# A change to a kernel

A Trainium2 kernel in raw Bass. Each change is traced through the code before it is run; then its result is given, and at the end why.

## The inputs

From the reference program:

~~~python
D_MODEL = 1024
BATCH = 1
SEQ = 256
DEPTH = 2
N_MIXERS = 2
RET_QK_DIM = 256
RET_HEADS = D_MODEL // RET_QK_DIM
RET_V_DIM = 2 * RET_QK_DIM
RET_QK = RET_HEADS * RET_QK_DIM
RET_V = RET_HEADS * RET_V_DIM
RET_CHUNK = 128
ROPE_BASE = 10000.0
DILATED_PAIRS = ((128, 1), (512, 4), (2048, 16))
ATT_GROUPS = 3
ATT_HEAD_DIM = 64
ATT_HEADS = D_MODEL // ATT_HEAD_DIM
ATT_GROUP_W = ATT_HEADS * ATT_HEAD_DIM
BAND_BLOCK = 128
NUM_BUCKETS = 32
MAX_DISTANCE = 2048
D_FF = ((8 * D_MODEL + 3 * 256 - 1) // (3 * 256)) * 256
DEEPNORM_ALPHA = (2 * DEPTH) ** 0.25
DEEPNORM_BETA = (8 * DEPTH) ** -0.25
LN_EPS = 1e-5
GN_EPS = 1e-5
D_MIX = D_MODEL
ATT_HEADS_2 = 8
ATT_HD = 64
D_ATT = ATT_HEADS_2 * ATT_HD
D_CONV = 256
CONV_GROUPS = 4
CONV_K = 31
D_RNN = 256
RNN_BLOCKS = 4
RNN_BD = D_RNN // RNN_BLOCKS
RNN_CONV_K = 4
RG_C = 8.0
Q_BLOCK = 128
EPS = 1e-6
Q0, Q1 = 0, D_ATT
K0, K1 = Q1, Q1 + D_ATT
V0, V1 = K1, K1 + D_ATT
F0, F1 = V1, V1 + ATT_HEADS_2
R0, R1 = C1, C1 + D_RNN
def setup_inputs(seed=0):
    out = dict(first_inputs(seed))
    for name, value in second_inputs(seed + 1).items():
        if name != "x":
            out[name + "_2"] = value
    return out
def setup_inputs(seed=0):
    import zlib
    import numpy as np
    out = dict(_drawn_inputs(seed))
    spreads = {}
    factors = {'rel_bias': 2.99,
     'norm1_g_2': 4.299,
     'conv_dw_b_2': 11.632,
     'conv_ln_g_2': 42.876,
     'conv_ln_b_2': 44.051,
     'rg_conv_b_2': 2.8,
     'rg_b_r_2': 24.07,
     'rg_b_i_2': 8.0,
     'norm2_g_2': 29.693,
     'final_g_2': 35.296}
    for name, (base, spread) in spreads.items():
        noise = np.random.default_rng([zlib.crc32(name.encode()), seed]).standard_normal(out[name].shape)
        drawn = base * np.exp(spread * noise) if base else spread * noise
        out[name] = __import__('jax').numpy.asarray(drawn.astype(out[name].dtype))
    for name, factor in factors.items():
        out[name] = (out[name] * factor).astype(out[name].dtype)
    return out
~~~

## The kernel

This version passes the check below. Parts that the changes do not touch are left out, as marked.

~~~python
from contextlib import ExitStack
import numpy as np
import concourse.bass as bass
from concourse import mybir
F32 = mybir.dt.float32
F32R = mybir.dt.float32r
U32 = mybir.dt.uint32
ACT = mybir.ActivationFunctionType
ALU = mybir.AluOpType
AX = mybir.AxisListType.X
P = 128
T = 256
D = 1024
DB = D // P
# ... lines 15 to 36 left out
RET_V, RET_QK, RET_G, RET_O = 16, 16, 32, 48
FFN_TILES = 6 * FU
ATT_TILES = 80
B2_TILES = 21 + 8 + 16 + 128 + 128
U_PICK, U_FREE = 56, 62
U_STEPS, U_LATE = 64, 66
START = {"ret": 0, "ffn0": 64, "att": 64 + FFN_TILES, "ffn1": 64 + FFN_TILES + ATT_TILES}
START["b0"] = START["ffn1"] + FFN_TILES
START["b1"] = START["b0"] + B2_TILES
TILES = START["b1"] + B2_TILES
EV = {"ret": 0, "ffn0": 32, "att": 32 + 4 * FU, "ffn1": 32 + 4 * FU + 48}
EV["b0"] = EV["ffn1"] + 4 * FU
# ... lines 49 to 52 left out
PAIR = {"ret": 0, "ffn0": 8, "ffn1": 8 + FU, "b0": 8 + 2 * FU, "b1": 8 + 2 * FU + 64}
# ... lines 54 to 62 left out
def build(nc, stream, x_in, consts, ret_c, att_c, vecs, rg_w, keys, scratch, out):
    with ExitStack() as ctx:
        def sb(name, cols, dt=F32):
            return ctx.enter_context(nc.sbuf_tensor(name, [P, *cols], dt))
        def sem(name):
            return ctx.enter_context(nc.semaphore(name))
        arena = sb("arena", [32768])
        xr = sb("xr", [NC_T, D])
# ... lines 71 to 102 left out
        zc, squares = ar(0, NC_T, D), ar(2048, D)
        ln_rows = ar(3072, 2, D)
# ... lines 105 to 110 left out
        norm_rows = nc.dram_tensor("norm_rows", (104, P), F32, kind="Internal").ap()
# ... lines 112 to 117 left out
        aq, ak, av = ar(8192, 24, T), ar(14336, 24, T), ar(20480, NC_T, G3 * D)
# ... lines 119 to 140 left out
        bd = ar(21632, 2, 2, P)
# ... lines 142 to 144 left out
        pq, pk = ar(8192, 16, T), ar(12288, 2, H2, P)
# ... lines 146 to 153 left out
        at_cand = pick_part(1152 + 4 * CANDS, 3, 2, 16)
        hot_out = [t[:, 0:2, :].rearrange("p h (a b) -> p h a b", a=16) for t in (mh, ml)]
        hot = [t.bitcast(F32) for t in hot_out]
        ee, ge = pick_part(0, 2, NC_T * H2, 16), pick_part(512, NC_T * H2, 16)
        tv, tf, ti = pick_part(768, 2, 2, 16), pick_part(832, 2, 2, 16), pick_part(896, 2, 2, 16).bitcast(U32)
        sv, ci = pick_part(960, 2, 16), pick_part(992, 2, 16).bitcast(U32)
        cr, crf = pick_part(1024, 2, 2, 16).bitcast(U32), pick_part(1088, 2, 2, 16)
        ci_cr = pick_part(992, 3, 2, 16).bitcast(U32)
        gd = pick_part(2176, 2, NC_T * H2)
        e1T, e2T, gT = (pickT[:, m, :] for m in range(3))
        oh = [t.rearrange("p a (b n) -> p (a b) n", b=2) for t in (mh, ml)]
        gated = [pick_part(512 * n, 4, P) for n in range(3)]
        raw_hid = [pick_part(1536 + T * n, T) for n in range(2)]
        hid = ar(0, NK, T)
        o_rows = ar(8192, NC_T, D)
        raw_ready = [sem(f"raw_ready{i}") for i in range(4)]
        w_hi, w_lo, mm_done, evac = sem("w_hi"), sem("w_lo"), sem("mm_done"), sem("evac")
        m_hi, m_lo = sem("m_hi"), sem("m_lo")
        const_in, vec_in, x_in_s, retc_in, attc_in = sem("const_in"), sem("vectors_in"), sem("x_in"), sem("retc_in"), sem("attc_in")
        x_turned, x_hi, x_lo = sem("x_turned"), sem("x_hi"), sem("x_lo")
        v_rows = [sem(f"value_rows{c}") for c in range(NC_T)]
        dve_step, act_step = sem("dve_step"), sem("act_step")
        n_acc0, n_row, n_mu, n_zc, n_std, n_by, n_turned, n_hi, n_lo, n_up = (
            sem(f"norm_{s}") for s in "first_chunk residual mean centred std diagonal turned "
            "hi lo updated".split())
        rows_in_vec, rows_copied, rows_stored, ln_in = (
            sem(f"norm_rows_{s}") for s in "turned copied stored loaded".split())
        rope_mm, rope_done = sem("rope_mm"), sem("rope_done")
        r_s, r_sd, r_y, r_yg, r_sq, r_var, r_std, r_out = (
            sem(f"ret_{s}") for s in "scores decayed y gated squares var std out".split())
        f_mid = sem("ffn_mid")
        silu_done, q_scaled = sem("silu_of_sums_done"), sem("att_queries_scaled")
        b_vec, b_vecc, b_store = sem("bias_vec"), sem("bias_vec_copied"), sem("bias_stored")
        b_in = [sem(f"bias_in{n}") for n in range(4)]
        a_shared, a_s1 = sem("att_scores_bank_shared"), sem("att_scores1")
        a_s, a_b, a_m1, a_m, a_e, a_p, a_t, a_tc, a_o, a_oc, a_hi, a_lo = (
            sem(f"att_{s}") for s in "scores biased max1 max exp probs turned turned_copied out out_copied hi lo".split())
        z_done, cum_done = sem("forget_z"), sem("forget_cum")
# ... lines 192 to 204 stand in the diff
        g_put, g_late = sem("peer_gates_put"), sem("peer_late_weighted")
        o_ready, o_stored = sem("out_ready"), sem("out_stored")
        block = ctx.enter_context(nc.Block())
        NORMS = [("ln", "acc", V_LNG, V_LNB), ("ln", "acc", V_LNG + 8, V_LNB + 8),
                 ("ln", "acc", V_LNG + 16, V_LNB + 16), ("ln", "acc", V_LNG + 24, V_LNB + 24),
                 ("rms", None, V_N1, None), ("rms", "acc", V_N2, None),
                 ("rms", "acc", V_N1 + 8, None), ("rms", "acc", V_N2 + 8, None),
                 ("rms", "acc", V_FIN, None)]
        split_before = [8 * sum(j not in (3, 8) for j in range(k)) for k in range(10)]
        ln_before = [sum(m == "ln" for m, *_ in NORMS[:k]) for k in range(10)]
        acc_before = [sum(src == "acc" for _, src, _, _ in NORMS[:k]) for k in range(10)]
        row_before = [2 * sum(src is not None for _, src, _, _ in NORMS[:k]) for k in range(10)]
        def acc_tiles(k):
            return [START["ffn0"], START["att"], START["ffn1"], START["b0"], 0,
                    START["b0"] + 29, START["b1"], START["b1"] + 29, TILES][k]
        @block.sync
        def _(sp):
            def load(slot, g):
                sp.dma_start(raw[:, slot, :], stream[bass.ds(g, 1), :, :].rearrange("a p n -> p (a n)")) \
                    .then_inc(raw_ready[slot], 16)
            def rows_behind(b):
                n = b - START["att"]
                if 14 <= n < 30 and (n - 14) % 4 < 3:
                    h, g = divmod((n - 14) // 4 * 3 + (n - 14) % 4, 3)
                elif 37 <= n < 73:
                    h, g = 4 + (n - 37) // 3, (n - 37) % 3
                else:
                    return
                if h == 0 and g == 0:
                    sp.wait_ge(b_store, 16)
                    sp.wait_ge(n_up, 4)
                if h >= 4:
                    sp.wait_ge(a_b, h - 3)
                sp.dma_start(bs[:, h % 4, g, :], bass.AP(
                    scratch.tensor, (g * AH + h) * 384, [[1, P], [1, T]])).then_inc(b_in[h % 4], 16)
            def one_by_one(first, sources):
                for b, g in enumerate(sources, first):
                    sp.wait_ge(mm_done, b - 3)
                    load(b % 4, g)
                    rows_behind(b)
            def in_order(first, end):
                a, z = (first + 3) // 4, end // 4
                one_by_one(first, range(first, 4 * a))
                with sp.Fori(a, z) as i:
                    for s in range(4):
                        sp.wait_ge(mm_done, i * 4 + (s - 3))
                        load(s, i * 4 + s)
                one_by_one(4 * z, range(4 * z, end))
            def in_parts(first, parts):
                for b, (g, part) in enumerate(parts, first):
                    if b >= 4:
                        sp.wait_ge(mm_done, b - 3)
                    elif b == 2:
                        sp.wait_ge(x_in_s, 16)
                    sp.dma_start(raw[:, b % 4, :].rearrange("p (m n) -> p m n", m=4),
                                 stream[bass.ds(g, 4), :, 2 * P * part:2 * P * (part + 1)].rearrange("m p n -> p m n")) \
                        .then_inc(raw_ready[b % 4], 16)
                    rows_behind(b)
            def value_parts(g, count):
                return [(g + j // 4 * 4, j % 4) for j in range(count)]
            def out_parts(g, order):
                return [(g + 4 * h, part) for part in order for h in range(2)]
            in_parts(0, value_parts(RET_V, 16))
            one_by_one(RET_QK, range(16))
            in_order(RET_G, START["att"])
            def att_pair(p):
                return [START["att"] + 24 * (i % 2) + 8 * (i // 2) + p for i in range(6)]
            one_by_one(START["att"], att_pair(0))
            in_parts(START["att"] + 6, value_parts(START["att"] + 48, 24))
            for p in range(1, DB):
                one_by_one(START["att"] + 24 + 6 * p, att_pair(p))
            in_parts(START["att"] + 72, [(START["att"] + 72 + 4 * h, part) for part, h in ATT_OUT])
            in_order(START["ffn1"], START["b0"])
            for name, end in (("b0", START["b1"]), ("b1", TILES)):
                g = START[name]
                one_by_one(g, [g + j for j in B_FIRST])
                in_parts(g + 7, value_parts(g + B_VALUES, 4))
                one_by_one(g + 11, [g + j for j in B_REST])
                in_parts(g + 21, out_parts(g + 21, B_PARTS))
                in_order(g + 29, end)
        @block.gpsimd
        def _(pool):
            pool.dma_start(xr[:, :, :], x_in.rearrange("(c p) d -> p c d", p=P)).then_inc(x_in_s, 16)
# ... lines 288 to 304 stand in the diff
            pool.wait_ge(n_up, 4)
# ... lines 306 to 317 stand in the diff
                pool.wait_ge(o_ready, c + 1)
                pool.dma_start(out[c * P:(c + 1) * P, :], o_rows[:, c, :]).then_inc(o_stored, 16)
            pool.wait_ge(o_stored, 32)
        @block.scalar
        def _(act):
            A = nc.scalar.activation
            steps = [0]
            def link(ins):
                steps[0] = steps[0] + 1
                ins.then_inc(act_step, 1)
                act.wait_ge(act_step, steps[0])
            def hi(b, i=None, body=0):
                if i is None and b >= TILES:
                    return
                n = 0 if i is None else i
                act.wait_ge(raw_ready[b % 4], 16 * (b // 4 + 1) + n * (4 * body))
                if b >= 4:
                    act.wait_ge(mm_done, (b - 3) + n * body)
                A(wh[b % 4][:, :, :], raw[:, b % 4, :].rearrange("p (a b) -> p a b", a=DB), ACT.Copy) \
                    .then_inc(w_hi, 1)
            def evacuate(g, e, dst, func=ACT.Copy, i=None, body=0, ebody=0, scale=1.0, bias=None,
                         src=None, rows=P, back=False):
                n = 0 if i is None else i
                act.wait_ge(mm_done, g + 1 + n * body)
                src = ps_t[0:rows, e % 2, 0:T] if src is None else src
                if back:
                    src = src.rearrange("p (c t) -> p c t", c=NC_T)[:, :, ::-1]
                    dst = dst.rearrange("p (c t) -> p c t", c=NC_T)
                kw = {} if bias is None else {"bias": bias}
                A(dst, src, func, scale=scale, **kw).then_inc(evac, 1)
            def run(g0, e0, count, dst, **kw):
                func = kw.get("func", ACT.Copy)
                with act.Fori(0, count // 4) as i:
                    if func != ACT.Copy:
                        A(unused, ones[:, 0:1], func)
                    for j in range(4):
                        hi(g0 + j + 2, i, 4)
                        evacuate(g0 + j, e0 + j, dst(i * 4 + j), i=i, body=4, **kw)
            def silu_of_sum(e, n, dst, i=None, body=0):
                act.wait_ge(evac, e + 1 + (0 if i is None else i * body))
                A(dst, sums[:, n % 2, :], ACT.Silu).then_inc(silu_done, 1)
            def values(g0, n0, count, dst):
                for m in range(count):
                    hi(g0 + m + 2)
                    if m % 4 == 3:
                        n = m // 4
                        act.wait_ge(mm_done, g0 + m + 1)
                        A(dst[:, 0, 512 * n:512 * (n + 1)], ps_a[:, 2 * ((n0 + n) % 2), :], ACT.Copy) \
                            .then_inc(v_rows[0], 1)
            def one(ap, n):
                return ap[:, bass.ds(n, 1), :].rearrange("p a b -> p (a b)")
            def pair_hi(src, u, i=None, step=0, tile=0, body=0):
                n = 0 if i is None else i
                if tile:
                    act.wait_ge(mm_done, tile + n * body)
                s = 2 * (u % 2)
                A(mh[:, s:s + 2, :], src, ACT.Copy).then_inc(m_hi, 1)
            def norm(k, nxt=None):
# ... lines 376 to 378 left out
                for c in range(NC_T):
                    if kind == "ln":
                        act.wait_ge(n_mu, 2 * ln_before[k] + c + 1)
                    elif source is None:
                        act.wait_ge(n_up, 2 * ln_before[k - 1] + c + 1)
# ... lines 384 to 387 left out
                    A(nst[:, c, 3:4], nst[:, c, 2:3], ACT.Sqrt, bias=vec[:, eps:eps + 1], scale=1.0 / D) \
                        .then_inc(n_std, 1)
                    if nxt is not None:
# ... lines 391 to 409 left out
            for m in range(16):
                hi(m + 2)
                if m % 4 == 3:
                    h = m // 4
                    v = vt[:, 0, RV * h:RV * (h + 1)]
                    act.wait_ge(mm_done, m + 1)
# ... lines 416 to 431 left out
            for n in range(16):
                hi(RET_G + n + 2)
# ... lines 434 to 450 left out
            norm(0, START["ffn0"])
            def ffn(k):
                name = f"ffn{k}"
                g0, e0, u0 = START[name], EV[name], PAIR[name]
# ... lines 455 to 459 left out
                def pair(u, tile, i=None):
                    n = 0 if i is None else i
# ... lines 462 to 474 left out
            norm(1, START["att"])
            g0, e0 = START["att"], EV["att"]
# ... lines 477 to 551 left out
            norm(2, START["ffn1"])
            ffn(1)
            norm(3)
            norm(4, START["b0"])
            for k in range(2):
                g0, e0 = START[f"b{k}"], EV[f"b{k}"]
# ... lines 558 to 584 left out
                for p in range(27):
# ... lines 586 to 608 left out
                    elif p == 10:
                        act.wait_ge(mm_done, g0 + 11)
# ... lines 611 to 646 left out
                def keys_scored(j):
                    for c in range(NC_T):
                        act.wait_ge(p_s, 8 * k + 2 * j + c + 1)
                        A(sc[:, 8 * c + 2 * j:8 * c + 2 * j + 2, :, :],
                          ps_a[:, (2 * j + c) % 4, :].rearrange("p (a b c) -> p a b c", a=2, b=2), ACT.Copy) \
                            .then_inc(p_sc, 1)
# ... lines 653 to 665 left out
                act.wait_ge(pick_step, 8 * PICK_STEPS * (k + 1))
                A(ge, ge, ACT.Exp).then_inc(p_exp, 1)
# ... lines 668 to 670 left out
                act.wait_ge(p_t, k + 1)
                for c in range(NC_T):
                    A(pickT[:, 0:3, c * P:(c + 1) * P], ps_x[:, c, 0:384].rearrange("p (a b) -> p a b", a=3),
                      ACT.Copy).then_inc(p_tc, 1)
# ... lines 675 to 686 left out
                def late_hidden(n):
                    g, m, known = gu + U_FREE + n, U_FREE + n, min(4 * n, T)
                    act.wait_ge(mm_done, g + 1)
# ... lines 690 to 697 left out
                def put_gates(n):
                    first = U_FREE + n + 1
                    act.wait_ge(g_mm, U_STEPS * k + n + 1)
                    A(hid[:, first:NK, 4 * n:4 * n + 4],
                      ps_a[:, n % 4, :].rearrange("p (t m) -> p m t", t=4)[:, first:NK, :], ACT.Copy).then_inc(g_put, 1)
                act.wait_ge(p_tc, 2 * (k + 1))
# ... lines 704 to 717 left out
                with act.Fori(0, 31) as i:
                    for j in range(4):
                        hi(gv + j + 2, i, 4)
                        if j % 2:
                            u = j // 2 + 2
                            pair_hi(hid[:, bass.ds(i * 4 + 2 * u, 2), :], u0 + u, i, 2, gv + j + 1, 4)
                for j in range(124, 126):
                    hi(gv + j + 2)
                norm(6 + 2 * k, START["b1"] if k == 0 else None)
        @block.vector
        def _(dve):
            V = nc.vector
            steps = [0]
            def link(ins, wait=True):
                steps[0] = steps[0] + 1
                ins.then_inc(dve_step, 1)
                if wait:
                    dve.wait_ge(dve_step, steps[0])
            def lo(b, i=None, body=0):
                if i is None and b >= TILES:
                    return
                n = 0 if i is None else i
                dve.wait_ge(w_hi, b + 1 + n * body)
                V.tensor_tensor(wl[b % 4][:, :, :], raw[:, b % 4, :].rearrange("p (a b) -> p a b", a=DB),
                                wh[b % 4][:, :, :].bitcast(F32), ALU.subtract).then_inc(w_lo, 1)
            def sum_halves(g, e, dst, i=None, body=0):
                dve.wait_ge(mm_done, g + 1 + (0 if i is None else i * body))
                V.tensor_reduce(dst, ps_t[:, e % 2, :].rearrange("p (a t) -> p t a", a=2), AX, ALU.add).then_inc(evac, 1)
            def pair_lo(src, u, i=None, step=0):
                n = 0 if i is None else i
                dve.wait_ge(m_hi, u + 1 + n * step)
                s = 2 * (u % 2)
                V.tensor_tensor(ml[:, s:s + 2, :], src, mh[:, s:s + 2, :].bitcast(F32), ALU.subtract) \
                    .then_inc(m_lo, 1)
            def residual(k, c):
                ln = NORMS[k][0] == "ln"
                total = {"accum_out": nst[:, c, 0:1]} if ln else {}
                return V.scalar_tensor_tensor(out=xr_halves[:, c, :, :], in0=xr_halves[:, c, :, :],
                                              scalar=ALPHA if ln else 1.0, in1=acc_rows[:, c, :, :],
                                              op0=ALU.mult, op1=ALU.add, **total)
            def norm(k, nxt=None, first_sum=None):
                kind, source, gain, bias = NORMS[k]
                ln, split = kind == "ln", k not in (3, 8)
                def chunk_row(c):
                    if source == "acc":
                        if c == 0:
                            dve.wait_ge(n_acc0, acc_before[k] + 1)
                        else:
                            dve.wait_ge(mm_done, acc_tiles(k))
                        residual(k, c).then_inc(n_row, 1)
                    if ln:
                        dve.wait_ge(n_row, row_before[k] + c + 1)
# ... lines 770 to 776 stand in the diff
                def scaled(c):
                    dve.wait_ge(n_std, 2 * k + c + 1)
                    link(V.reciprocal(nst[:, c, 4:5], nst[:, c, 3:4]))
                    if split:
                        V.tensor_scalar(by_rstd[:, c, :], ident, nst[:, c, 4:5], None, ALU.mult).then_inc(n_by, 1)
                def updated(c):
                    V.scalar_tensor_tensor(out=xr[:, c, :], in0=zc[:, c, :], scalar=nst[:, c, 4:5],
                                           in1=ln_rows[:, 1, :], op0=ALU.mult, op1=ALU.add).then_inc(n_up, 1)
                chunk_row(0)
                if ln:
                    centred(0)
                chunk_row(1)
                scaled(0)
# ... lines 790 to 796 stand in the diff
                    centred(1)
                elif split:
                    lo(nxt)
                scaled(1)
                if k == 3:
                    updated(1)
                elif k == 8:
                    V.scalar_tensor_tensor(out=o_rows[:, 1, :], in0=xr[:, 1, :], scalar=nst[:, 1, 4:5],
                                           in1=ln_rows[:, 0, :], op0=ALU.mult, op1=ALU.mult).then_inc(o_ready, 1)
                if not split:
                    return
                lo(nxt if ln else nxt + 1)
                for b in range(DB):
                    dve.wait_ge(n_hi, split_before[k] + b + 1)
                    if ln:
                        V.scalar_tensor_tensor(out=xl[:, b, :], in0=zT[b], scalar=vec[:, bias + b:bias + b + 1],
                                               in1=xh[:, b, :].bitcast(F32), op0=ALU.add, op1=ALU.subtract) \
                            .then_inc(n_lo, 1)
                    else:
                        V.scalar_tensor_tensor(out=xl[:, b, :], in0=zT[b], scalar=vec[:, gain + b:gain + b + 1],
                                               in1=xh[:, b, :].bitcast(F32), op0=ALU.mult, op1=ALU.subtract) \
                            .then_inc(n_lo, 1)
                if ln:
                    lo(nxt + 1)
                    for c in range(NC_T):
                        lo(nxt + 2 + c)
                        updated(c)
                        if c == 0:
                            first_sum()
            lo(0)
            lo(1)
            dve.wait_ge(const_in, 16)
            dve.wait_ge(vec_in, 16)
            V.tensor_tensor(head_rows[:, :], ident[:, 0:H2], ident[:, 32:32 + H2], ALU.add).then_inc(rows_in, 1)
            lam = vec[:, V_LAM:V_LAM + 4]
            link(V.tensor_scalar(spw[:, 0, :], lam, -1.0, None, ALU.mult))
            V.tensor_tensor(spw[:, 1, :], spw[:, 0, :], lam, ALU.max).then_inc(sp_abs, 1)
            for g in range(4):
# ... lines 835 to 850 left out
            def values(g0, n0, count, dst):
                for m in range(count):
                    lo(g0 + m + 2)
                    if m % 4 == 3:
                        n = m // 4
                        dve.wait_ge(mm_done, g0 + m + 1)
                        V.tensor_copy(dst[:, 1, 512 * n:512 * (n + 1)], ps_a[:, 2 * ((n0 + n) % 2) + 1, :]) \
                            .then_inc(v_rows[1], 1)
            for m in range(16):
                lo(m + 2)
                if m % 4 == 3:
                    h = m // 4
                    v, bank = vt[:, 1, RV * h:RV * (h + 1)], ps_a[:, 2 * (h % 2) + 1, :]
                    dve.wait_ge(mm_done, m + 1)
# ... lines 865 to 902 left out
            for n in range(16):
                lo(RET_G + n + 2)
                if n >= 2:
                    dve.wait_ge(silu_done, n - 1)
                sum_halves(RET_G + n, 16 + n, sums[:, n % 2, :])
# ... lines 908 to 945 left out
            def a_sums(k, g, e, u, j, i=None):
                n = 0 if i is None else i
# ... lines 948 to 952 left out
            norm(0, START["ffn0"], lambda: a_sums(0, START["ffn0"], EV["ffn0"], 0, 0))
            def ffn(k):
                name = f"ffn{k}"
                g0, e0, u0 = START[name], EV[name], PAIR[name]
                silus = 16 + 2 * FU * k
                def mid(u, e, i=None):
                    n = 0 if i is None else i
# ... lines 960 to 981 left out
            g0, e0 = START["att"], EV["att"]
# ... lines 983 to 991 left out
            norm(1, START["att"], lambda: qk_sum(0, 0))
# ... lines 993 to 1065 left out
            norm(2, START["ffn1"], lambda: a_sums(1, START["ffn1"], EV["ffn1"], 0, 0))
            ffn(1)
            norm(3)
            norm(4, START["b0"])
            for k in range(2):
                g0, e0 = START[f"b{k}"], EV[f"b{k}"]
# ... lines 1072 to 1094 left out
                def taps(first, end, blocks=(0, 1)):
                    for t in range(first, end):
# ... lines 1097 to 1119 left out
                def mixed_lo(hi_done, lo_done, first):
                    dve.wait_ge(hi_done, k + 1)
                    b = slice(first, first + 2)
# ... lines 1123 to 1161 left out
                dve.wait_ge(mm_done, g0 + 11)
# ... lines 1163 to 1220 left out
                def count(ins):
                    pick[0] = pick[0] + 1
                    ins.then_inc(pick_step, 1)
                def so_far(i):
                    dve.wait_ge(pick_step, PICK_STEPS * (8 * k + i) + pick[0])
# ... lines 1226 to 1231 left out
                for i in range(8):
# ... lines 1233 to 1248 left out
                    first, second = slice(0, 8), slice(8, 16)
                    cur = sc[:, n:n + 2, :, :]
                    dve.wait_ge(p_sc, 8 * k + i + 1)
                    for a, s in sides:
                        count(V.max(tv[:, a, s, first], cur[:, a, s, :]))
                    so_far(i)
                    for a, s in sides[:3]:
                        key_at(a, s, first, cur)
                    tile()
                    key_at(1, 1, first, cur)
                    for a, s in sides:
                        count(V.match_replace(best[:, a, s, :], tv[:, a, s, first], cur[:, a, s, :], LOWEST))
# ... lines 1261 to 1275 left out
                    for a in range(2):
                        count(V.max(sv[:, a, first], cand[:, a, :]))
                    so_far(i)
                    count(V.tensor_copy(tf, ti))
                    for a in range(2):
                        count(V.max_index(ci[:, a, first], sv[:, a, first], cand[:, a, :]))
                    tile()
                    for a in range(2):
                        count(V.match_replace(cand2[:, a, :], sv[:, a, first], cand[:, a, :], LOWEST))
# ... lines 1285 to 1325 left out
                dve.wait_ge(p_exp, k + 1)
                link(V.tensor_reduce(gd[:, 0, :], ge, AX, ALU.add))
                link(V.reciprocal(gd[:, 1, :], gd[:, 0, :]))
                V.tensor_tensor(ge, ge, gd[:, 1, :].unsqueeze(2).to_broadcast([P, NC_T * H2, 16]), ALU.mult) \
                    .then_inc(p_e, 1)
                for j in range(U_PICK + 4, U_FREE + 2):
                    lo(gu + j)
                dve.wait_ge(p_tc, 2 * (k + 1))
# ... lines 1334 to 1367 left out
                with dve.Fori(0, 31) as i:
                    for j in range(4):
                        lo(gv + j + 2, i, 4)
                        if j % 2:
                            u = j // 2 + 2
                            pair_lo(hid[:, bass.ds(i * 4 + 2 * u, 2), :], u0 + u, i, 2)
                for j in range(124, 126):
                    lo(gv + j + 2)
                norm(6 + 2 * k, START["b1"] if k == 0 else None)
        @block.tensor
        def _(pe):
            M = nc.tensor.matmul
            def passes(out_ap, parts_l, parts_r, first=True, last=True, skip=False):
                (lh, ll), (rh, rl) = parts_l, parts_r
                M(out_ap, lh, rh, start=first, stop=False, skip_group_check=skip)
                M(out_ap, lh, rl, start=False, stop=False, skip_group_check=skip)
                return M(out_ap, ll, rh, start=False, stop=last, skip_group_check=skip)
            def wait_tile(b, i, body):
                pe.wait_ge(w_lo, b + 1 + (0 if i is None else i * body))
            def wait_free(e, i, ebody):
                if e >= 2:
                    pe.wait_ge(evac, e - 1 + (0 if i is None else i * ebody))
            def tile_a(b, e, i=None, body=0, ebody=0, norm=None):
                wait_tile(b, i, body)
                wait_free(e, i, ebody)
                for c in range(DB):
                    if norm is not None:
# ... lines 1395 to 1397 left out
                ins.then_inc(mm_done, 1)
            def tile_sums(b, e, i=None, body=0, ebody=0, norm=None):
# ... lines 1400 to 1402 left out
                for c in range(DB):
                    if norm is not None:
# ... lines 1405 to 1408 left out
                ins.then_inc(mm_done, 1)
            def tile_b(b, u, j, first=False, last=False, i=None, body=0, ustep=0):
                wait_tile(b, i, body)
                pe.wait_ge(m_lo, u + 1 + (0 if i is None else i * ustep))
                s = 2 * (u % 2) + j
                for c in range(NC_T):
                    t = slice(c * P, (c + 1) * P)
                    for h in range(2):
                        ins = passes(ps_a[:, 2 * c + h, :], (mh[:, s, t], ml[:, s, t]),
                                     (wh[b % 4][:, 4 * h:4 * h + 4, :].rearrange("p a b -> p (a b)"),
                                      wl[b % 4][:, 4 * h:4 * h + 4, :].rearrange("p a b -> p (a b)")),
                                     first, last, skip=True)
                ins.then_inc(mm_done, 1)
            def last_pair(b, u):
# ... lines 1423 to 1435 left out
                ins.then_inc(mm_done, 2)
            def out_part(b, first, h, part, mixed, wait_part):
                wait_tile(b, None, 0)
                wait_part(part)
                for kb in range(2):
                    high, low = mixed(2 * part + kb)
                    for c in range(NC_T):
                        t = slice(c * P, (c + 1) * P)
                        ins = passes(ps_a[:, 2 * c + h, :], (high[:, t], low[:, t]),
                                     (wh[b % 4][:, kb:DB:2, :], wl[b % 4][:, kb:DB:2, :]),
                                     first and kb == 0, False, skip=True)
                ins.then_inc(mm_done, 1)
            def last_parts(b, part, mixed, wait_part):
# ... lines 1449 to 1459 left out
                ins.then_inc(mm_done, 2)
# ... lines 1461 to 1464 left out
            def values(g0, n0, count):
                for m in range(count):
# ... lines 1467 to 1479 left out
                    ins.then_inc(mm_done, 1)
# ... lines 1481 to 1483 left out
            def norm(k):
                kind = NORMS[k][0]
                src = zc if kind == "ln" else xr
                for c in range(NC_T):
                    pe.wait_ge(n_by, split_before[k] // 4 + c + 1)
                    if kind == "ln":
                        pe.wait_ge(n_zc, 2 * ln_before[k] + c + 1)
# ... lines 1491 to 1551 left out
            for n in range(16):
                tile_sums(RET_G + n, 16 + n)
# ... lines 1554 to 1563 left out
            tile_b(RET_O, 0, 0, first=True)
# ... lines 1565 to 1574 left out
            def ffn(k):
                name = f"ffn{k}"
                g0, e0, u0 = START[name], EV[name], PAIR[name]
                for j in range(4):
                    tile_sums(g0 + j, e0 + j, norm=2 * k if j == 0 else None)
                for v in range(2):
# ... lines 1581 to 1583 left out
                    for j in range(2):
                        tile_b(b + 4 + j, u0 + v, j, first=(v == 0 and j == 0))
# ... lines 1586 to 1595 left out
            g0, e0 = START["att"], EV["att"]
# ... lines 1597 to 1653 left out
            def att_values(p):
                pe.wait_ge(a_tc, 6 * p + 6)
                for g in range(G3):
                    for s in range(2):
                        c0 = g * D + (2 * p + s) * HD
                        M(ps[64 * s:64 * s + HD, 7, T:2 * T], av[:, 0, c0:c0 + HD],
                          turned_at[s][:, g * T:(g + 1) * T], start=(g == 0), stop=False, skip_group_check=True)
                for g in range(G3):
                    for s in range(2):
                        c0, o = g * D + (2 * p + s) * HD, 768 + g * P
# ... lines 1664 to 1671 left out
            def att_out(j):
                part, h = ATT_OUT[j]
                out_part(g0 + 72 + j, part == 0, h, part, att_mixed, att_part)
            for p in range(1, DB):
                for i in range(6):
                    tile_sums(g0 + 24 + 6 * p + i, e0 + 6 * p + i)
                    if i == 0:
                        if p > 1:
                            att_turn(2 * p - 3)
                        att_scores1(p - 1)
                    elif i == 1 and p > 1:
                        att_values(p - 2)
                    elif i == 2:
                        att_scores0(p - 1)
                    elif i == 5:
                        att_turn(2 * p - 2)
            att_out(0)
            att_turn(13)
            pe.wait_ge(evac, e0 + 48)
            att_scores1(7)
            att_out(1)
            att_values(6)
            att_scores0(7)
            att_out(2)
            pe.wait_ge(a_m, AH)
            pe.wait_ge(a_tc, 3 * AH - 6)
            att_out(3)
            att_turn(14)
            att_out(4)
            att_turn(15)
            att_out(5)
            att_values(7)
            last_parts(g0 + 78, 3, att_mixed, att_part)
            norm(2)
            ffn(1)
            norm(4)
            for k in range(2):
                g0, e0 = START[f"b{k}"], EV[f"b{k}"]
# ... lines 1710 to 1716 stand in the diff
                    ins.then_inc(rg_mm, 1)
                def att2_scores(j):
                    if j:
                        pe.wait_ge(a_e, n0 + 2 * j)
                    else:
                        pe.wait_ge(rg_sig, 4 * (k + 1))
                        pe.wait_ge(cum_done, k + 1)
                        pe.wait_ge(mask_in, 2 * (k + 1))
                        pe.wait_ge(rows_in, 1)
                    pe.wait_ge(evac, e0 + 9 + 2 * j)
                    for c in (1, 0):
                        w = T if c else P
                        o = 0 if c else T
                        for s in range(2):
                            r = 64 * s
                            M(ps[:, s, o:o + w], q2[r:r + HD, j, c * P:(c + 1) * P], k2[r:r + HD, j, 0:w],
                              start=True, stop=False)
                        for s in range(2):
                            decayed = head_rows[:, 2 * j + s:2 * j + s + 1].to_broadcast([P, P])
                            M(ps[:, s, o:o + w], decayed, decay_r[:, 0:w], start=False, stop=False)
                            ins = M(ps[:, s, o + w - P:o + w], ident_r, tri_r, start=False, stop=True)
                            if c == 0:
                                ins.then_inc(a_s, 1)
                def att2_turn(h):
                    s = h % 2
                    pe.wait_ge(a_p, n0 + h + 1)
                    if h:
                        pe.wait_ge(a_tc, 3 * AH + H2 * k + h)
                    nc.tensor.transpose(ps_x[:, 0, 0:P], p2[:, s, T:T + P], ident)
                    nc.tensor.transpose(ps_x[:, 0, P:T], p2[:, s, 0:P], ident)
                    nc.tensor.transpose(ps_x[:, 0, T:T + P], p2[:, s, P:T], ident).then_inc(a_t, 1)
                def att2_out(j):
                    pe.wait_ge(a_tc, 3 * AH + H2 * k + 2 * j + 2)
                    if j == 0:
                        all_values(11 + k)
                    if j:
                        pe.wait_ge(a_oc, n0 + 2 * j)
                    for s in range(2):
# ... lines 1755 to 1761 left out
                def value_part(b, part):
# ... lines 1763 to 1769 left out
                    ins.then_inc(mm_done, 1)
# ... lines 1771 to 1774 left out
                    ins.then_inc(done, 1)
                def b_mixed(d):
                    return (mh[:, 1 + d, :], ml[:, 1 + d, :]) if d < 3 else (xh[:, d, :], xl[:, d, :])
                def b_part(part):
                    if part < 2:
                        pe.wait_ge(a_lo, DB + 4 * k + 2 * part + 2)
                    else:
                        pe.wait_ge(cv_lo if part == 2 else rg_lo, k + 1)
                for p in range(27):
                    if p < 7:
                        tile_a(g0 + p, e0 + p, norm=4 + 2 * k if p == 0 else None)
                    elif p < 11:
                        value_part(g0 + p, p - 7)
                    elif p < 21:
                        tile_a(g0 + p, e0 + p - 4)
                    else:
                        if p == 21:
                            pe.wait_ge(a_e, n0 + H2)
                        out_part(g0 + p, p < 23, (p - 21) % 2, B_PARTS[(p - 21) // 2], b_mixed, b_part)
                    j = (p - 13) // 2
                    if p == 5:
                        rnn_gates()
                    elif 13 <= p < 23 and p % 2:
                        if j:
                            att2_turn(2 * j - 1)
                        if j < 4:
                            att2_scores(j)
                    elif 14 <= p < 23:
                        if j:
                            att2_out(j - 1)
                        if j < 4:
                            att2_turn(2 * j)
                    elif p == 23:
                        pe.wait_ge(evac, e0 + 17)
                        conv_sum(cy, cv_y, 0, cv_mean)
                    elif p == 24:
                        conv_sum(csq, cv_sq, 1, cv_var)
                last_parts(g0 + 27, B_PARTS[3], b_mixed, b_part)
# ... lines 1813 to 1819 stand in the diff
                        for h in (2 * j, 2 * j + 1):
                            for s in range(2):
                                o = (h % 2) * 256 + s * P
                                ins = M(ps_a[:, (2 * j + c) % 4, o:o + P], pq[:, 2 * h + s, c * P:(c + 1) * P],
                                        pk[:, s, h, :], start=True, stop=True)
                        ins.then_inc(p_s, 1)
                for q in range(16):
                    tile_a(g0 + 29 + q, e0 + 17 + q, norm=5 + 2 * k if q == 0 else None)
                    if q in (4, 8, 12):
                        key_scores(q // 4 - 1)
                for q in range(4):
                    tile_a(g0 + 45 + q, e0 + 33 + q)
                    if q == 0:
                        key_scores(3)
                run(tile_a, g0 + 49, e0 + 37, U_PICK - 4)
                for j in range(U_PICK, U_PICK + 4):
                    tile_a(g0 + 45 + j, e0 + 33 + j)
                pe.wait_ge(p_e, k + 1)
                for c in range(NC_T):
                    for m, src in enumerate((ee[:, 0, :, :], ee[:, 1, :, :], ge)):
                        ins = nc.tensor.transpose(ps_x[:, c, m * P:(m + 1) * P],
                                                  src[:, 8 * c:8 * c + 8, :].rearrange("p h j -> p (h j)"), ident)
                ins.then_inc(p_t, 1)
                for j in range(U_PICK + 4, U_FREE):
                    tile_a(g0 + 45 + j, e0 + 33 + j)
                def gates(n):
                    pe.wait_ge(g_gated, U_STEPS * k + n + 1)
                    if n >= 4:
                        pe.wait_ge(g_mul, U_STEPS * k + n - 3)
                        pe.wait_ge(g_put, U_STEPS * k + n - 3)
                    elif n == 0:
                        pe.wait_ge(p_sc, 8 * (k + 1))
                    for j in range(4):
                        ins = M(ps_a[:, n % 4, j * P:(j + 1) * P], gated[n % 3][:, j, :],
                                oh[n % 2][:, 4 + j, :].bitcast(F32), start=True, stop=True)
                    ins.then_inc(g_mm, 1)
                for n in range(U_LATE):
                    tile_a(g0 + 45 + U_FREE + n, e0 + 33 + U_FREE + n)
# ... lines 1858 to 1861 left out
                for j in range(4):
                    tile_b(gv + j, u0 + j // 2, j % 2, first=(j == 0))
# ... lines 1864 to 1910 left out
def kernel(**inputs):
# ... lines 1912 to 1937 left out
    for k in range(2):
        w = a["w_in_2"][k]
        forget = np.zeros((D, P), np.float32)
# ... lines 1941 to 1963 left out
    rg_w = np.zeros((2, P, 2, 2, P), np.float32)
    for m, name in enumerate(("rg_w_r_2", "rg_w_i_2")):
        for h in range(4):
            r = slice(64 * (h % 2), 64 * (h % 2) + 64)
            rg_w[:, r, m, h // 2, r] = a[name][:, h]
    keys = np.stack([a["peer_k1_2"], a["peer_k2_2"]], 1).transpose(0, 4, 1, 2, 3)
# ... lines 1970 to 1973 left out
    arrays = {"stream": stream, "x": a["x"].reshape(T, D), "consts": constants(), "ret_c": retention_constants(),
              "att_c": att_c, "vecs": vecs, "rg_w": rg_w, "keys": keys}
# ... lines 1976 to 1979 left out
    out = nc.dram_tensor("out_dram", (T, D), F32, kind="ExternalOutput").ap()
    build(nc, args["stream"], args["x"], args["consts"], args["ret_c"], args["att_c"], args["vecs"],
          args["rg_w"], args["keys"], scratch, out)
    r = run_bass_kernel_spmd(nc, [{k + "_dram": v for k, v in arrays.items()}], core_ids=[0])
    return r.results[0]["out_dram"].reshape(1, T, D)
~~~

## The check

Each version is built for the chip and then run in the instruction-level simulator with its race detector on. The run must end, and the outputs must be finite and agree with the reference within bounds. A version can fail by a data race, a semaphore race, a deadlock, NaN or inf, wrong values, a read of memory that it has not written, or a refusal by the build. The simulator fills memory that was never written with NaN and refuses most reads of bytes that still belong to an earlier tile. The race detector takes semaphore waits and drains, with what follows from them, as order. Queue order serves between TensorE's matmuls and transposes, except in the row-tile case below; on another engine it does not order a compute instruction's write after an earlier compute instruction's read, whatever the distance. It also counts as data races, when nothing orders them, two engines on one PSUM bank and 32-partition quadrant, reads included; two matmuls from different row tiles of one tiling mode into one bank and quadrant; and two Pool instructions in which different Q7 cores both read or both write the same 16 partitions, the cores being counted from each operand's start partition. A wait on an engine's compute instruction covers its earlier compute instructions. Most reads of SBUF or PSUM bytes last written under another tensor's name are refused, padding included.

## Change 1, to the kernel above

~~~diff
--- before.py
+++ after.py
@@ -192,13 +192,14 @@
         z_abs, z_ln = sem("forget_abs"), sem("forget_ln")
         cv_y, cv_mean, cv_cen, cv_sq, cv_var, cv_std, cv_n, cv_o = (
             sem(f"conv_{s}") for s in "y mean centred squares var std normed out".split())
+        k_in = [sem(f"keys_in{j}") for j in range(4)]
         bd_in, xc_done, rg_mm, rg_sig, rg_la, rg_exp, rg_m2, rg_mult, rg_o = (
             sem(s) for s in "bd_in rnn_x rnn_mm rnn_sigmoid rnn_log_a rnn_exp rnn_m2 rnn_mult rnn_out".split())
         sp_abs, sp_exp = sem("rate_abs"), sem("rate_exp")
         mask_in, rows_in = sem("mask_rounded"), sem("head_rows_in")
         cv_hi, cv_lo, rg_hi, rg_lo = sem("conv_hi"), sem("conv_lo"), sem("rnn_hi"), sem("rnn_lo")
-        k_in, p_s, p_sc, pick_step, p_exp, p_e, p_t, p_tc = (
-            sem(s) for s in "keys_in peer_scores peer_scores_copied peer_pick_step peer_exp "
+        p_s, p_sc, pick_step, p_exp, p_e, p_t, p_tc = (
+            sem(s) for s in "peer_scores peer_scores_copied peer_pick_step peer_exp "
             "peer_picked peer_turned peer_turned_copied".split())
         g_hot, g_gated = sem("peer_onehots"), sem("peer_gated_rows")
         g_mm, g_mul = sem("peer_gates"), sem("peer_weighted")
@@ -288,17 +289,21 @@
             pool.dma_start(vec[:, :], vecs).then_inc(vec_in, 16)
             pool.wait_ge(x_turned, 4)
             pool.dma_start(rc, ret_c).then_inc(retc_in, 16)
-            def gains(k):
-                pool.dma_start(ln_rows, bass.AP(norm_rows.tensor, 8 * k * P, [[0, P], [32 * P, 2], [1, D]])) \
-                    .then_inc(ln_in, 16)
+            def gains(k, first=None):
+                for n in range(8):
+                    if first is not None:
+                        pool.wait_ge(mm_done, first + 3 * n)
+                    pool.dma_start(ln_rows[:, n // 4, n % 4 * T:(n % 4 + 1) * T],
+                                   bass.AP(norm_rows.tensor, 32 * P * (n // 4) + 8 * k * P + n % 4 * T, [[0, P], [1, T]])) \
+                        .then_inc(ln_in, 16)
             pool.wait_ge(rows_copied, 1)
             pool.dma_start(norm_rows, vec_rows[0:104, :]).then_inc(rows_stored, 16)
             pool.wait_ge(rows_stored, 16)
-            gains(0)
-            pool.wait_ge(n_up, 2)
-            gains(1)
+            gains(0, RET_G)
             pool.wait_ge(n_lo, split_before[1])
             pool.dma_start(ac[0:33, :], att_c).then_inc(attc_in, 16)
+            pool.wait_ge(n_up, 2)
+            gains(1, START["ffn0"] + 8)
             pool.wait_ge(b_vecc, G3)
             pool.dma_start(scratch.rearrange("g h x -> h g x"), bv[0:AH, :, :]).then_inc(b_store, 16)
             pool.wait_ge(b_store, 16)
@@ -306,12 +311,18 @@
             pool.wait_ge(a_b, AH)
             gains(2)
             pool.wait_ge(n_up, 6)
-            gains(3)
+            gains(3, START["ffn1"] + 8)
             for k in range(2):
+                g0 = START[f"b{k}"]
                 pool.wait_ge(n_lo, split_before[5 + 2 * k])
-                pool.dma_start(bd, rg_w[k]).then_inc(bd_in, 16)
+                for m in range(2):
+                    pool.wait_ge(mm_done, g0 + 1 + m)
+                    pool.dma_start(bd[:, m, :, :], rg_w[k, :, m, :, :]).then_inc(bd_in, 16)
                 pool.wait_ge(n_lo, split_before[6 + 2 * k])
-                pool.dma_start(pk, keys[k]).then_inc(k_in, 16)
+                for j in range(4):
+                    pool.wait_ge(mm_done, g0 + 30 + 3 * j)
+                    for m in range(2):
+                        pool.dma_start(pk[:, m, 2 * j:2 * j + 2, :], keys[k, :, m, 2 * j:2 * j + 2, :]).then_inc(k_in[j], 16)
             pool.wait_ge(m_lo, PAIR["b1"] + 10)
             pool.dma_start(ln_rows[:, 0, :], bass.AP(norm_rows.tensor, V_FIN * P, [[0, P], [1, D]])).then_inc(ln_in, 16)
             for c in range(NC_T):
@@ -770,7 +781,7 @@
                         V.tensor_scalar(nst[:, c, 1:2], nst[:, c, 0:1], -1.0 / D, None, ALU.mult).then_inc(n_mu, 1)
                 def centred(c):
                     if c == 0:
-                        dve.wait_ge(ln_in, 16 * (ln_before[k] + 1))
+                        dve.wait_ge(ln_in, 8 * 16 * (ln_before[k] + 1))
                     dve.wait_ge(n_mu, 2 * ln_before[k] + c + 1)
                     V.scalar_tensor_tensor(out=zc[:, c, :], in0=xr[:, c, :], scalar=nst[:, c, 1:2],
                                            in1=ln_rows[:, 0, :], op0=ALU.add, op1=ALU.mult).then_inc(n_zc, 1)
@@ -790,7 +801,7 @@
                 if k == 3:
                     updated(0)
                 elif k == 8:
-                    dve.wait_ge(ln_in, 16 * 5)
+                    dve.wait_ge(ln_in, 8 * 16 * 4 + 16)
                     V.scalar_tensor_tensor(out=o_rows[:, 0, :], in0=xr[:, 0, :], scalar=nst[:, 0, 4:5],
                                            in1=ln_rows[:, 0, :], op0=ALU.mult, op1=ALU.mult).then_inc(o_ready, 1)
                 if ln:
@@ -1710,7 +1721,7 @@
                 n0 = AH + H2 * k
                 def rnn_gates():
                     pe.wait_ge(xc_done, k + 1)
-                    pe.wait_ge(bd_in, 16 * (k + 1))
+                    pe.wait_ge(bd_in, 2 * 16 * (k + 1))
                     for m in range(2):
                         for b in range(2):
                             ins = M(ps_a[:, m, b * T:(b + 1) * T], bd[:, m, b, :], xc[:, b, :], start=True, stop=True)
@@ -1813,7 +1824,7 @@
                 norm(5 + 2 * k)
                 def key_scores(j):
                     pe.wait_ge(evac, e0 + 17 + 4 * j + 4)
-                    pe.wait_ge(k_in, 16 * (k + 1))
+                    pe.wait_ge(k_in[j], 32 * (k + 1))
                     for c in range(NC_T):
                         if j >= 2:
                             pe.wait_ge(p_sc, 8 * k + 2 * j + c - 3)
~~~

### Trace

1. Hunks in order.
   - Semaphores: `k_in` becomes a list of four; the group of names loses one on each side.
   - Pool: `gains` becomes eight DMAs into `ln_rows`, with optional waits on `mm_done`. The `ac` load moves ahead of `wait_ge(n_up, 2)` and `gains(1)`. `gains(3)` gets a starting tile. `bd` loads in two parts and `pk` in eight, each behind `mm_done`.
   - DVE: `ln_in` targets change in `centred` and for k == 8.
   - PE: the `bd_in` target becomes 32(k+1), and `k_in[j]` waits for 32(k+1).

2. Names. The reduced tuple unpacks seven targets, `p_s` to `p_tc`. Its strings are peer_scores, peer_scores_copied, peer_pick_step, peer_exp, peer_picked, peer_turned and peer_turned_copied, so seven again. The printed uses of `k_in` are the pool increment and the PE wait, and both are indexed. The net growth is three semaphores. The printed declarations come to roughly 120, and the Trainium skill's overview gives 256 per core.

3. Shapes of `gains`. For n=0 the destination is `ln_rows[:, 0, 0:256]`. For n=3 it is columns 768:1024 of row 0, for n=4 it is row 1 columns 0:256, and for n=7 it is row 1 columns 768:1024. The source offset is `32*P*(n//4) + 8*k*P + n%4*T`. At n=7, k=1 this gives 4096 + 1024 + 768 elements. The old pattern had the second half at 32*P and columns from 8*k*P, so the bytes are identical. The partition step 0 is on a DRAM source, which may repeat. All eight pieces tile the [P, 2, 1024] buffer with no overlap.

4. Count of `ln_in`. Each call adds 8*16 = 128. Norms 0 to 3 wait for 128, 256, 384 and 512. At k == 8 the wait is 512+16 = 528, which matches four calls plus the one V_FIN load. Can increments of a later call fill in for a missing earlier one? `gains(1)` starts behind n_up 2, which DVE raises only after norm 0's wait for 128. `gains(2)` follows n_up 4 and `gains(3)` follows n_up 6. The V_FIN load is behind `m_lo` of b1. At each wait the maximum possible count therefore equals the target, so it means that every DMA landed. The skill's DMA page warns about two DMAs sharing a semaphore with intermediate thresholds, and none is used here.

5. Can the `mm_done` waits in `gains(0, RET_G)` hang? RET_G is 32, so the waits are 32, 35, ..., 53. Retention ends at tile 63, before norm 0 needs `ln_in`. Tiles up to 53 need `x`, the constants and `rc`. Pool issues `x` and `rc` before `gains(0)`, and ACT loads the constants, so no loop forms.

6. `gains(1, START["ffn0"]+8)`: START is 64, so the waits are 72 to 93. D_FF is 2816. Three 1024x2816 matrices in 128x1024 pieces make 66 tiles, so ffn0 covers 64 to 129. The wait for 93 is met inside ffn0 and norm 1 comes at 130. Behind it in the pool queue stand the bias store and then `gains(2)`. The printed reader of `b_store` is `rows_behind` at START["att"]+14, far later. `gains(3)`: ffn1 starts at 130+80 = 210, so the waits are 218 to 239, below 276, where norm 3 follows. Neither blocks its consumer.

7. Does late writing of `ln_rows` meet another user of arena 3072:5120? The old code filled the same bytes earlier and they had to survive until the same norm. No other writer can therefore lie in between. The WAR on the previous rows is closed by n_up 2 and n_up 6, since `updated(1)` is the last reader.

8. The moved `ac` load. It formerly stood after n_up 2 as well as n_lo 8, and now only after n_lo 8. In DVE's norm 0, n_lo 8 comes before `updated(0)`, `first_sum()` and `updated(1)`, so the guard really weakened. Could `ac` overlap what those touch? The alias of `ac` is left out. They touch `zc`, `nst`, `ln_rows`, `xr` and the FFN sum buffer. All of these are written or read again in ffn0 or norm 1, while the old code already had `ac` loaded by then and kept it for attention. An overlap would have broken the passing kernel.

9. Other engines at n_lo 8: the eighth `n_lo` follows the eighth `n_hi` from ACT, which follows PE's transposes of both chunks. Retention's readers on ACT, PE and DVE precede those. The order that protected `ac` from retention data still stands. Moving it ahead of the `mm_done` waits also means that a consumer of `attc_in` cannot be held by `gains(1)`.

10. `bd`: g0 = 276 for b0. Pool waits for n_lo 32 as before, then `mm_done` 277 and 278. `rnn_gates` runs after tile p=5, at `mm_done` 282, and PE's tiles 0 and 1 need no `bd`. `bd[:, m, :, :]` is [P, 2, 128] and `rg_w[k, :, m, :, :]` is the same, from an array (2, P, 2, 2, P). The wait for 32 covers both halves. In b1 both further DMAs come behind norm 6, past the first wait, and the target is 64.

11. `pk`: the waits are g0+30, 33, 36 and 39, after the unchanged n_lo wait. `key_scores(0)` comes after tile q=4, so `mm_done` is g0+34. `key_scores(1)` comes at g0+38, (2) at g0+42, and (3) at g0+46 after the first tile of the next group. Every pool wait is already satisfiable at that point on PE's own earlier tiles.

12. Is each head read behind its own load? For j=1 the DMAs write `pk[:, 0, 2:4, :]` and `pk[:, 1, 2:4, :]`. The matmul reads `pk[:, s, h, :]` with h in (2, 3) and s in (0, 1). j=3 gives heads 6 and 7 on both sides. Two DMAs give 32 per block iteration, matching 32(k+1). The second block's loads sit behind n_lo of norm 7, after all first-block waits. The transpose (0, 4, 1, 2, 3) puts m and h at axes 2 and 3, so the source slices match.

13. Could delayed `pk` pieces land on live data at arena 12288:14336? The old load came after the same n_lo and its bytes lived until `key_scores(3)`. The delayed pieces end by g0+39 plus their transfer, and each is awaited by its `key_scores`. `hid` overlaps this range, but its rows there, 48 to 55, are written only after their own tiles, which PE runs after all the scores. No gap appears.

14. Weighing: the riskiest new access is the earlier `ac` DMA, ordered only by `wait_ge(n_lo, split_before[1])`. The chain n_hi to n_lo and the lifetime of `ac` through ffn0 and norm 1 close it. The split semaphores total exactly, and every `mm_done` threshold falls before its consumer. The left-out aliases and any hidden use of `k_in` leave a small remainder. The forecast is that the version passes.

Verdict before the run: it passes the check (chance of passing: 94 in 100).

### Result

The version passed the check.

## Why change 1 passed

A near version failed with a semaphore race:

~~~text
SemaphoreRace: PE (I-15103) waits for semaphore $199 keys_in >= 32, which can be met by Pool (I-760) (incremented it to 16), Pool (I-761) (incremented it to 32) and also by Pool (I-763) (incremented it to 48), Pool (I-764) (incremented it to 64): on hardware the wait may pass after either.
~~~

From that version to this one:

~~~diff
--- before.py
+++ after.py
@@ -193,4 +193,5 @@
         cv_y, cv_mean, cv_cen, cv_sq, cv_var, cv_std, cv_n, cv_o = (
             sem(f"conv_{s}") for s in "y mean centred squares var std normed out".split())
+        k_in = [sem(f"keys_in{j}") for j in range(4)]
         bd_in, xc_done, rg_mm, rg_sig, rg_la, rg_exp, rg_m2, rg_mult, rg_o = (
             sem(s) for s in "bd_in rnn_x rnn_mm rnn_sigmoid rnn_log_a rnn_exp rnn_m2 rnn_mult rnn_out".split())
@@ -198,6 +199,6 @@
         mask_in, rows_in = sem("mask_rounded"), sem("head_rows_in")
         cv_hi, cv_lo, rg_hi, rg_lo = sem("conv_hi"), sem("conv_lo"), sem("rnn_hi"), sem("rnn_lo")
-        k_in, p_s, p_sc, pick_step, p_exp, p_e, p_t, p_tc = (
-            sem(s) for s in "keys_in peer_scores peer_scores_copied peer_pick_step peer_exp "
+        p_s, p_sc, pick_step, p_exp, p_e, p_t, p_tc = (
+            sem(s) for s in "peer_scores peer_scores_copied peer_pick_step peer_exp "
             "peer_picked peer_turned peer_turned_copied".split())
         g_hot, g_gated = sem("peer_onehots"), sem("peer_gated_rows")
@@ -322,5 +323,5 @@
                     pool.wait_ge(mm_done, g0 + 30 + 3 * j)
                     for m in range(2):
-                        pool.dma_start(pk[:, m, 2 * j:2 * j + 2, :], keys[k, :, m, 2 * j:2 * j + 2, :]).then_inc(k_in, 16)
+                        pool.dma_start(pk[:, m, 2 * j:2 * j + 2, :], keys[k, :, m, 2 * j:2 * j + 2, :]).then_inc(k_in[j], 16)
             pool.wait_ge(m_lo, PAIR["b1"] + 10)
             pool.dma_start(ln_rows[:, 0, :], bass.AP(norm_rows.tensor, V_FIN * P, [[0, P], [1, D]])).then_inc(ln_in, 16)
@@ -1824,5 +1825,5 @@
                 def key_scores(j):
                     pe.wait_ge(evac, e0 + 17 + 4 * j + 4)
-                    pe.wait_ge(k_in, 16 * (8 * k + 2 * j + 2))
+                    pe.wait_ge(k_in[j], 32 * (k + 1))
                     for c in range(NC_T):
                         if j >= 2:
~~~

The place most easily broken is the split `pk` load. Pool issues head pair j once `mm_done` reaches g0 + 30 + 3j, so pair 1 is released at g0 + 33. PE reaches `key_scores(0)` only after tile q = 4, at g0 + 34, when pair 1 may already be in flight.

The near version counted all eight DMAs on one `keys_in` and waited for `16 * (8 * k + 2 * j + 2)`, which is 32 at k = 0, j = 0. Its message says that I-760 and I-761, or also I-763 and I-764, can meet this wait. These are likely pair 0 and pair 1. The Trainium skill's DMA page gives the rule: each engine posts its own increment, so a later DMA's completions can fill an earlier one's count.

Here `.then_inc(k_in[j], 16)` and `pe.wait_ge(k_in[j], 32 * (k + 1))` keep the pairs apart. Per block only two DMAs raise `k_in[j]`, and the wait asks for both in full. The next block's loads stand behind the `n_lo` wait for norm 7, after the first block's scores.

`bd_in` and `ln_in` stay shared, but each wait asks for the whole total issued by then: 32 and 64, then 128, 256, 384, 512 and 528.

On a chip. No chip run of this version is shown, and a pass in the simulator leaves that open.

The trace in hindsight. The forecast was right. Step 12 decided it: two DMAs per pair and block give 32(k+1), and the second block's loads come after the first block's waits. Step 4 did the same for `ln_in` and cited the page's warning about a shared semaphore; the trace did not spell out that one shared `keys_in` would have raced. Step 11's thresholds recount correctly: g0 + 34, 38, 42 and 46 against releases at g0 + 30, 33, 36 and 39. Steps 5, 7, 8, 9 and 13 rested partly on left-out lines: the users of `rc`, the aliases of `ac`, the retention readers and the hidden-row writes. The pass settles for the checker the doubts about the moved `ac` load and the late `pk` pieces.

To carry over. When one load is split into DMAs that are waited for piece by piece, check for each wait whether DMAs of a later piece can already be in flight on the same semaphore. A shared count is sound only where each increment that the wait does not count is ordered after the wait or after the increments that it counts.
